# A change to a kernel

A Trainium2 kernel in raw Bass. Each change is traced through the code before it is run; then its result is given, and at the end why.

## The inputs

From the reference program:

~~~python
D_MODEL = 1024
BATCH = 1
SEQ = 256
DEPTH = 1
ATTN_HEADS = 8
ATTN_HEAD_DIM = 64
ATTN_WIDTH = ATTN_HEADS * ATTN_HEAD_DIM
MOBA_BLOCK = 256
MOBA_TOP_K = 3
Q_BLOCK = 128
MLSTM_HEADS = 4
MLSTM_HEAD_DIM = 128
MLSTM_WIDTH = MLSTM_HEADS * MLSTM_HEAD_DIM
MLSTM_CHUNK = 128
CONV_WIDTH = 4
FFN_HIDDEN = -(-8 * D_MODEL // (3 * 256)) * 256
NORM_EPS = 1e-6
IN_SPLITS = (ATTN_WIDTH, ATTN_WIDTH, ATTN_WIDTH,
             MLSTM_WIDTH, MLSTM_WIDTH, MLSTM_WIDTH, MLSTM_WIDTH,
             MLSTM_HEADS, MLSTM_HEADS, D_MODEL, D_MODEL)
IN_WIDTH = sum(IN_SPLITS)
kernel_name = 'hybrid_moba_mlstm_swiglu'
_drawn_inputs = setup_inputs
def setup_inputs(seed: int = 0) -> dict:
    key = jax.random.key(seed)
    ks = jax.random.split(key, 16)
    f32 = jnp.float32
    nrm = lambda k, shp: jax.random.normal(k, shp, f32)
    return {
        'x': nrm(ks[0], (BATCH, SEQ, D_MODEL)),
        'mix_norm_g': 1.0 + 0.02 * nrm(ks[1], (DEPTH, D_MODEL)),
        'w_in': nrm(ks[2], (DEPTH, D_MODEL, IN_WIDTH)) * D_MODEL ** -0.5,
        'conv_qk': nrm(ks[3], (DEPTH, CONV_WIDTH, 2 * MLSTM_WIDTH)) * CONV_WIDTH ** -0.5,
        'b_igate': 0.1 * nrm(ks[4], (DEPTH, MLSTM_HEADS)),
        'b_fgate': jnp.linspace(3.0, 6.0, MLSTM_HEADS, dtype=f32)[None, :] + 0.1 * nrm(ks[5], (DEPTH, MLSTM_HEADS)),
        'mlstm_norm_g': 1.0 + 0.02 * nrm(ks[6], (DEPTH, MLSTM_WIDTH)),
        'w_out_attn': nrm(ks[7], (DEPTH, ATTN_WIDTH, D_MODEL)) * ATTN_WIDTH ** -0.5,
        'w_out_mlstm': nrm(ks[8], (DEPTH, MLSTM_WIDTH, D_MODEL)) * MLSTM_WIDTH ** -0.5,
        'w_o': nrm(ks[9], (DEPTH, D_MODEL, D_MODEL)) * D_MODEL ** -0.5,
        'ffn_norm_g': 1.0 + 0.02 * nrm(ks[10], (DEPTH, D_MODEL)),
        'w_ffn_gate': nrm(ks[11], (DEPTH, D_MODEL, FFN_HIDDEN)) * D_MODEL ** -0.5,
        'w_ffn_up': nrm(ks[12], (DEPTH, D_MODEL, FFN_HIDDEN)) * D_MODEL ** -0.5,
        'w_ffn_down': nrm(ks[13], (DEPTH, FFN_HIDDEN, D_MODEL)) * FFN_HIDDEN ** -0.5,
        'final_norm_g': 1.0 + 0.02 * nrm(ks[14], (D_MODEL,)),
    }
def setup_inputs(seed=0):
    import zlib
    import numpy as np
    out = dict(_drawn_inputs(seed))
    spreads = {}
    factors = {'mix_norm_g': 2.738,
     'b_igate': 64.0,
     'mlstm_norm_g': 5.43,
     'ffn_norm_g': 4.402,
     'final_norm_g': 8.265}
    for name, (base, spread) in spreads.items():
        noise = np.random.default_rng([zlib.crc32(name.encode()), seed]).standard_normal(out[name].shape)
        drawn = base * np.exp(spread * noise) if base else spread * noise
        out[name] = jnp.asarray(drawn.astype(out[name].dtype))
    for name, factor in factors.items():
        out[name] = (out[name] * factor).astype(out[name].dtype)
    return out
~~~

## The kernel

This version passes the check below. Parts that the changes do not touch are left out, as marked.

~~~python
from contextlib import ExitStack
import concourse.bass as bass
from concourse import mybir
ALU = mybir.AluOpType
ACT = mybir.ActivationFunctionType
F32 = mybir.dt.float32
F32R = mybir.dt.float32r
BF16 = mybir.dt.bfloat16
P = 128
S = 256
T = S // P
D = 1024
KT = D // P
H_A, D_A = 8, 64
H_M, D_M = 4, 128
W_A, W_M = H_A * D_A, H_M * D_M
CONV = 4
F = 2816
EPS = 1e-6
MASKED = -1e30
LOWEST = -3.0e38
Q_A, K_A, V_A = 0, W_A, 2 * W_A
Q_M = 3 * W_A
K_M, V_M, O_M = Q_M + W_M, Q_M + 2 * W_M, Q_M + 3 * W_M
I_M = Q_M + 4 * W_M
G_A = I_M + 2 * H_M
G_M = G_A + D
CH = 2048
RAW = 3
RING = 6
BLOCKS = [Q_M, K_M, Q_A, K_A, V_A, V_M, O_M, G_A, G_A + 512, G_M, G_M + 512]
FEATURE_MAJOR = 4
GATES = 7
NB = len(BLOCKS)
C_OUT = 2 * NB
C_WO = C_OUT + 4
C_FFN = C_WO + 4
FG = F // 256
FIRST = 0
QUARTERS = tuple(slice(D // 4 * n, D // 4 * (n + 1)) for n in range(4))
HALVES = (slice(0, D // 2), slice(D // 2, D))
WARM = 23
AHEAD = 4
def slot_of(c):
    return c % RING
def build(nc, x, mix_norm_g, w_in, conv_qk, b_igate, b_fgate, mlstm_norm_g, w_out_attn,
# ... lines 47 to 53 left out
    gate_k = w_ffn_gate[0].rearrange("(k p) n -> p k n", p=P)
    up_k = w_ffn_up[0].rearrange("(k p) n -> p k n", p=P)
    down_k = w_ffn_down[0].rearrange("(k p) n -> p k n", p=P)
    with ExitStack() as ctx:
        def sb(name, shape, dt=F32):
            return ctx.enter_context(nc.sbuf_tensor(name, shape, dt))
        def sem(name):
            return ctx.enter_context(nc.semaphore(name))
        w_raw = sb("w_raw", [P, RAW, CH])
        w_hi = sb("w_hi", [P, RING, CH], F32R)
        w_lo = sb("w_lo", [P, RING, CH], F32R)
        hT = sb("hT", [P, KT, 2, S], F32R)
        hT_hi, hT_lo = hT[:, :, 0, :], hT[:, :, 1, :]
        yT_hi = sb("yT_hi", [P, 8, S], F32R)
        yT_lo = sb("yT_lo", [P, 8, S], F32R)
        x_sb = sb("x_sb", [P, T * D])
        region_a = sb("region_a", [P, T * D])
        region_b = sb("region_b", [P, T * D])
        v_att = sb("v_att", [P, T * W_A])
        v_ml = sb("v_ml", [P, T * H_M * (D_M + 1)])
        o_sb = sb("o_sb", [P, T * W_M])
        w_ml = sb("w_ml", [P, H_M * 384])
        pT = sb("pT", [P, 2, 384])
        alibi = sb("alibi", [P, H_A, 384], BF16)
        ident = sb("ident", [P, P])
# ... lines 79 to 102 left out
        hid = region_a[:, 0:1024].rearrange("p (s n) -> p s n", s=2)
        up_sum = region_a[:, 1024:2048].rearrange("p (s n) -> p s n", s=2)
# ... lines 105 to 124 left out
        pp = ctx.enter_context(nc.psum_tensor("pp", [P, 4, 512], F32))
        pa = ctx.enter_context(nc.psum_tensor("pa", [P, 4, 512], F32))
        xT = [pa[:, k % 4, k // 4 * S:(k // 4 + 1) * S] for k in range(KT)]
        def score_bank(p, e):
            return pa[:, 2 * (1 - p % 2) + e, :]
# ... lines 130 to 139 left out
        def conv_in(ft):
            return pp[:, ft, 0:S] if ft < 4 else k_in[:, ft - 4, :]
# ... lines 142 to 155 left out
        chunk_loaded = [sem(f"chunk_loaded{s}") for s in range(RAW)]
        hi_ready = sem("hi_ready")
        lo_ready = sem("lo_ready")
        chunk_used = sem("chunk_used")
# ... lines 160 to 175 left out
        normed = sem("normed")
# ... lines 177 to 184 left out
        turned = sem("turned")
        hT_hi_set = sem("hT_hi_set")
        hT_lo_set = sem("hT_lo_set")
# ... lines 188 to 236 left out
        silu_f_done = sem("silu_f_done")
        hid_turned = sem("hid_turned")
        gate_rest = sem("gate_rest")
        up_rest = sem("up_rest")
        gate_summed = sem("gate_summed")
        up_summed = sem("up_summed")
        prod_done = sem("prod_done")
        a_hi_set = sem("a_hi_set")
        a_lo_set = sem("a_lo_set")
# ... lines 246 to 257 left out
        def chunk_source(c):
# ... lines 259 to 269 left out
            return (gate_k, up_k)[c - C_FFN][:, :, 0:256]
        def as_source(ap, src):
            return ap.rearrange("p (k n) -> p k n", n=src.shape[-1])
        @block.sync
        def _(sp):
            def load(c, src):
                if c >= RAW:
                    sp.wait_ge(lo_ready, c - RAW + 1)
                if c == RAW:
                    sp.wait_ge(first_half_lo, 1)
                if c == 0:
                    sp.dma_start(as_source(w_raw[:, 0, 0:CH // 2], src), src[:, 0:2]).then_inc(first_half_loaded, 16)
                    sp.dma_start(as_source(w_raw[:, 0, CH // 2:CH], src), src[:, 2:4]).then_inc(chunk_loaded[0], 16)
                else:
                    sp.dma_start(as_source(w_raw[:, c % RAW, :], src), src).then_inc(chunk_loaded[c % RAW], 16)
            sp.dma_start(x_t[:, 0], x_d[:, 0]).then_inc(x_loaded[0], 16)
            sp.dma_start(x_t[:, 1], x_d[:, 1]).then_inc(x_loaded[1], 16)
            for c in range(C_FFN + 2):
                load(c, chunk_source(c))
# ... lines 289 to 302 left out
            with sp.Fori(0, (FG - 1) // 2) as i:
                for j in range(2):
                    c = C_FFN + 2 + 3 * j
                    srcs = (gate_k[:, :, bass.ds(i * 512 + 256 * (1 + j), 256)],
                            up_k[:, :, bass.ds(i * 512 + 256 * (1 + j), 256)],
                            down_k[:, bass.ds(i * 4 + 2 * j, 2), :])
                    for r, src in enumerate(srcs):
                        slot = (c + r) % RAW
                        sp.wait_ge(lo_ready, i * 6 + (c + r - RAW + 1))
                        n = 1024 if r == 2 else 256
                        sp.dma_start(w_raw[:, slot, :].rearrange("p (k n) -> p k n", n=n), src
                                     ).then_inc(chunk_loaded[slot], 16)
            c = C_FFN + 2 + 3 * (FG - 1)
            load(c, down_k[:, 2 * (FG - 1):2 * FG, :])
# ... lines 317 to 391 left out
        def _(act):
            def split_hi(c):
                act.wait_ge(chunk_loaded[c % RAW], 16 * (c // RAW + 1))
                if c >= RING:
                    act.wait_ge(chunk_used, c - RING + 1)
                nc.scalar.activation(w_hi[:, slot_of(c), :], w_raw[:, c % RAW, :], ACT.Copy).then_inc(hi_ready, 1)
# ... lines 398 to 437 left out
            def read_gate(b):
                n = b - GATES
                read_block(b, lambda t: (ra_t, rb_t)[n // 2][:, t, 512 * (n % 2):512 * (n % 2 + 1)], ACT.Sigmoid)
# ... lines 441 to 598 left out
            split_hi(C_FFN + 4)
            split_hi(C_FFN + 5)
            act.wait_ge(chunk_used, C_FFN + 2)
            nc.scalar.activation(hid[:, 0, :].rearrange("p (t n) -> p t n", t=T), pa[:, 2:4, 0:256], ACT.Silu
                                 ).then_inc(silu_f_done, 1)
            split_hi(C_FFN + 6)
            act.wait_ge(hid_turned, 1)
            nc.scalar.activation(yT_hi[:, 0:2, :], pp[:, 3, :].rearrange("p (f n) -> p f n", f=2), ACT.Copy
                                 ).then_inc(a_hi_set, 1)
            split_hi(C_FFN + 7)
            def hidden(i, g):
                def two(ap):
                    return ap[:, g % 2, :].rearrange("p (f n) -> p f n", f=2)
                act.wait_ge(chunk_used, i * 6 + (C_FFN + 3 * g))
                if i is not FIRST:
                    act.wait_ge(a_lo_set, i * 2 + (g - 1))
                nc.scalar.activation(two(hid), pa[:, 0:2, S:2 * S], ACT.Copy).then_inc(gate_rest, 1)
                act.wait_ge(chunk_used, i * 6 + (C_FFN + 3 * g + 1))
                nc.scalar.activation(two(up_sum), pa[:, 2:4, S:2 * S], ACT.Copy).then_inc(up_rest, 1)
                act.wait_ge(gate_summed, i * 2 + g)
                nc.scalar.activation(hid[:, g % 2, :], hid[:, g % 2, :], ACT.Silu).then_inc(silu_f_done, 1)
                act.wait_ge(prod_done, i * 2 + g + 1)
                if i is not FIRST:
                    act.wait_ge(chunk_used, i * 6 + (C_FFN + 3 * g - 1))
                nc.scalar.activation(yT_hi[:, 2 * (g % 2):2 * (g % 2) + 2, :],
                                     hid[:, g % 2, :].rearrange("p (f n) -> p f n", f=2), ACT.Copy
                                     ).then_inc(a_hi_set, 1)
            hidden(FIRST, 1)
            with act.Fori(1, (FG - 1) // 2) as i:
                for j in range(2):
                    c = C_FFN + 2 + 3 * j
                    for r in range(3):
                        act.wait_ge(chunk_loaded[(c + r) % RAW], i * 32 + 16 * ((c + r) // RAW + 1))
                        act.wait_ge(chunk_used, i * 6 + (c + r - RING + 1))
                        nc.scalar.activation(w_hi[:, slot_of(c + r), :], w_raw[:, (c + r) % RAW, :], ACT.Copy
                                             ).then_inc(hi_ready, 1)
                    hidden(i, j)
            split_hi(C_FFN + 2 + 3 * (FG - 1))
            hidden((FG - 1) // 2, 0)
# ... lines 638 to 662 left out
        def _(dve):
# ... lines 664 to 668 left out
            def split_lo(c):
                dve.wait_ge(hi_ready, c + 1)
                nc.vector.tensor_tensor(w_lo[:, slot_of(c), :], w_raw[:, c % RAW, :],
                                        w_hi[:, slot_of(c), :].bitcast(F32), ALU.subtract).then_inc(lo_ready, 1)
# ... lines 673 to 780 left out
            def residual(t, n, bank, done, value, ready):
                half = slice(512 * n, 512 * (n + 1))
                dve.wait_ge(done, value)
                nc.vector.tensor_tensor(x_t[:, t, half], bank, x_t[:, t, half], ALU.add).then_inc(ready, 1)
# ... lines 785 to 988 left out
            split_lo(C_FFN + 3)
            split_lo(C_FFN + 4)
            split_lo(C_FFN + 5)
            dve.wait_ge(silu_f_done, 1)
            dve.wait_ge(chunk_used, C_FFN + 2)
            first = hid[:, 0, :].rearrange("p (t n) -> p t n", t=T)
            nc.vector.tensor_tensor(first, pa[:, 2:4, 256:512], first, ALU.mult).then_inc(prod_done, 1)
            split_lo(C_FFN + 6)
            dve.wait_ge(a_hi_set, 1)
            nc.vector.tensor_tensor(yT_lo[:, 0:2, :], pp[:, 3, :].rearrange("p (f n) -> p f n", f=2),
                                    yT_hi[:, 0:2, :].bitcast(F32), ALU.subtract).then_inc(a_lo_set, 1)
            split_lo(C_FFN + 7)
            def hidden(i, g):
                def two(ap):
                    return ap[:, g % 2, :].rearrange("p (f n) -> p f n", f=2)
                dve.wait_ge(gate_rest, i * 2 + g)
                nc.vector.tensor_tensor(two(hid), pa[:, 0:2, 0:S], two(hid), ALU.add).then_inc(gate_summed, 1)
                dve.wait_ge(up_rest, i * 2 + g)
                nc.vector.tensor_tensor(two(up_sum), pa[:, 2:4, 0:S], two(up_sum), ALU.add).then_inc(up_summed, 1)
                dve.wait_ge(silu_f_done, i * 2 + g + 1)
                dve.wait_ge(up_summed, i * 2 + g)
                nc.vector.tensor_tensor(hid[:, g % 2, :], up_sum[:, g % 2, :], hid[:, g % 2, :], ALU.mult
                                        ).then_inc(prod_done, 1)
                dve.wait_ge(a_hi_set, i * 2 + g + 1)
                part = (slice(None), slice(2 * (g % 2), 2 * (g % 2) + 2), slice(None))
                nc.vector.tensor_tensor(yT_lo[part], hid[:, g % 2, :].rearrange("p (f n) -> p f n", f=2),
                                        yT_hi[part].bitcast(F32), ALU.subtract).then_inc(a_lo_set, 1)
            hidden(FIRST, 1)
            with dve.Fori(1, (FG - 1) // 2) as i:
                for j in range(2):
                    c = C_FFN + 2 + 3 * j
                    for r in range(3):
                        dve.wait_ge(hi_ready, i * 6 + (c + r + 1))
                        nc.vector.tensor_tensor(w_lo[:, slot_of(c + r), :], w_raw[:, (c + r) % RAW, :],
                                                w_hi[:, slot_of(c + r), :].bitcast(F32), ALU.subtract
                                                ).then_inc(lo_ready, 1)
                    hidden(i, j)
            split_lo(C_FFN + 2 + 3 * (FG - 1))
            hidden((FG - 1) // 2, 0)
# ... lines 1028 to 1061 left out
        def _(pe):
# ... lines 1063 to 1080 left out
            def token_product(o, aT_hi, aT_lo, k, t, w, s, start, stop):
                tok = slice(t * P, (t + 1) * P)
                mm(o, aT_hi[:, k, tok], w_hi[:, s, w], start=start, stop=False)
                mm(o, aT_lo[:, k, tok], w_hi[:, s, w], start=False, stop=False)
                return mm(o, aT_hi[:, k, tok], w_lo[:, s, w], start=False, stop=stop)
# ... lines 1086 to 1322 left out
            for t in range(T):
                tok = slice(t * P, (t + 1) * P)
                s = slot_of(C_FFN)
                pe.wait_ge(hT_lo_set, 14 + 2 * t)
                pe.wait_ge(lo_ready, C_FFN + 2)
                for k in range(KT):
                    w = (slice(None), slice(s, s + 2), slice(256 * k, 256 * (k + 1)))
                    o = pa[:, 2 + t, :]
# ... lines 1331 to 1333 left out
                    if t == 0 and k == 4:
                        turn(rb_t[:, 1], (pp[:, 0, :], pp[:, 1, :]), 2)
                if t == 1:
                    ins.then_inc(chunk_used, 2)
            def down(a, s, t, k, start, stop):
                for n in range(2):
                    ins = token_product(pp[:, 2 * t + n, :], yT_hi, yT_lo, 2 * a + k, t,
                                        slice(1024 * k + 512 * n, 1024 * k + 512 * (n + 1)), s, start, stop)
                return ins
            def group(i, g):
                start = i is FIRST and g == 1
                c = C_FFN + 3 * g - 1
                for r in range(2):
                    pe.wait_ge(lo_ready, i * 6 + (c + r + 1))
                    if not start:
                        pe.wait_ge((gate_summed, up_summed)[r], i * 2 + (g - 1))
                    elif r == 1:
                        pe.wait_ge(prod_done, 1)
                    split_chunk(c + r, pa[:, 2 * r:2 * r + 2, :]).then_inc(chunk_used, 1)
                    if start and r == 0:
                        pe.wait_ge(prod_done, 1)
                        for f in range(2):
                            for t in range(T):
                                ins = nc.tensor.transpose(
                                    pp[:, 3, f * S + t * P:f * S + (t + 1) * P],
                                    hid[:, 0, t * 256 + f * P:t * 256 + (f + 1) * P], ident[:, :])
                        ins.then_inc(hid_turned, 1)
                pe.wait_ge(lo_ready, i * 6 + (c + 3))
                pe.wait_ge(a_lo_set, i * 2 + g)
                for t in range(T):
                    for k in range(2):
                        ins = down((g - 1) % 2, slot_of(c + 2), t, k, start and k == 0, False)
                ins.then_inc(chunk_used, 1)
            group(FIRST, 1)
            group(FIRST, 2)
            with pe.Fori(1, (FG - 1) // 2) as i:
                group(i, 1)
                group(i, 2)
            c = C_FFN + 2 + 3 * (FG - 1)
            pe.wait_ge(lo_ready, c + 1)
            pe.wait_ge(a_lo_set, FG)
            for t in range(T):
                for o, start, cols in ((pp[:, 2 * t, :], False, HALVES[0]), (pp[:, 2 * t + 1, :], False, HALVES[1])
# ... lines 1377 to 1379 left out
                    for k in range(2):
                        ins = token_product(o, yT_hi, yT_lo, 2 * ((FG - 1) % 2) + k, t,
# ... lines 1382 to 1384 left out
_INS = ['x', 'mix_norm_g', 'w_in', 'conv_qk', 'b_igate', 'b_fgate', 'mlstm_norm_g', 'w_out_attn',
        'w_out_mlstm', 'w_o', 'ffn_norm_g', 'w_ffn_gate', 'w_ffn_up', 'w_ffn_down', 'final_norm_g']
def kernel(**inputs):
# ... lines 1388 to 1392 left out
    for name in _INS:
        a = np.ascontiguousarray(inputs[name])
        arrays[f"in_{name}"] = a
        args.append(nc.dram_tensor(f"in_{name}", a.shape, mybir.dt.from_np(a.dtype), kind="ExternalInput").ap())
    args.append(nc.dram_tensor("out_x", (1, S, D), F32, kind="ExternalOutput").ap())
# ... lines 1398 to 1400 left out
~~~

## The check

Each version is built for the chip and then run in the instruction-level simulator with its race detector on. The run must end, and the outputs must be finite and agree with the reference within bounds. A version can fail by a data race, a semaphore race, a deadlock, NaN or inf, wrong values, a read of memory that it has not written, or a refusal by the build. The simulator fills memory that was never written with NaN and refuses most reads of bytes that still belong to an earlier tile.

## Change 1, to the kernel above

~~~diff
--- before.py
+++ after.py
@@ -35,14 +35,48 @@
 C_OUT = 2 * NB
 C_WO = C_OUT + 4
 C_FFN = C_WO + 4
-FG = F // 256
-FIRST = 0
+SETS = 3
+PLAIN = 2 + SETS
+FORMS = ("B11", "T1", "dA", "T2", "B22", "dB", "T3", "B21", "dN", "T4", "NG", "NU")
+SUMS = ("T1", "T2", "T3", "T4")
 QUARTERS = tuple(slice(D // 4 * n, D // 4 * (n + 1)) for n in range(4))
 HALVES = (slice(0, D // 2), slice(D // 2, D))
 WARM = 23
 AHEAD = 4
 def slot_of(c):
     return c % RING
+def forms_of(p):
+    if p == SETS:
+        return ("dA", "dB", "dN")
+    return tuple(n for n in FORMS if p or n != "dB")
+def places():
+    at, c = {}, C_FFN + 4
+    for p in range(SETS + 1):
+        for name in forms_of(p):
+            at[p, name] = c
+            c += 1
+    return at
+def landings():
+    n = [(C_FFN + 4 - r + RAW - 1) // RAW for r in range(RAW)] + [0]
+    where = {}
+    a, b, c, d = 1, 2, 3, 0
+    for p in range(SETS + 1):
+        for name, buf in (("B11", a), ("B12", b), ("B22", c), ("dA", d), ("dB", a), ("B21", d), ("dN", b),
+                          ("NG", a), ("NU", c)):
+            if p == SETS and name not in ("dA", "dB", "dN") or p == 0 and name == "dB":
+                continue
+            if p == SETS:
+                buf = {"dA": a, "dB": b, "dN": c}[name]
+            n[buf] += 1
+            where[p, name] = (buf, 16 * n[buf])
+        a, b, c, d = d, b, a, c
+    return where
+AT = places()
+LANDED = landings()
+def set_column(p):
+    return 512 + 768 * p
+def plain_column(n):
+    return 256 * n if n < 2 else 1024 + 768 * (n - 2)
 def build(nc, x, mix_norm_g, w_in, conv_qk, b_igate, b_fgate, mlstm_norm_g, w_out_attn,
           w_out_mlstm, w_o, ffn_norm_g, w_ffn_gate, w_ffn_up, w_ffn_down, final_norm_g, out):
     x_d = x[0].rearrange("(t p) n -> p t n", p=P)
@@ -69,12 +103,19 @@
         x_sb = sb("x_sb", [P, T * D])
         region_a = sb("region_a", [P, T * D])
         region_b = sb("region_b", [P, T * D])
+        v_ml = sb("v_ml", [P, T * H_M * (D_M + 1)])
+        at_v_att = nc.sbuf_base
         v_att = sb("v_att", [P, T * W_A])
-        v_ml = sb("v_ml", [P, T * H_M * (D_M + 1)])
         o_sb = sb("o_sb", [P, T * W_M])
+        w_raw3 = nc.alloc_sbuf_tensor_at("w_raw3", [P, CH], F32, offset=at_v_att)
+        at_w_ml = nc.sbuf_base
         w_ml = sb("w_ml", [P, H_M * 384])
         pT = sb("pT", [P, 2, 384])
         alibi = sb("alibi", [P, H_A, 384], BF16)
+        sb("sums_end", [P, 256])
+        hS = nc.alloc_sbuf_tensor_at("hS", [P, 2, 4, 512], F32R, offset=at_w_ml)
+        assert nc.sbuf_base - at_w_ml == 2 * 4 * 512 * 4 and at_w_ml - at_v_att == CH * 4
+        hid_n = sb("hid_n", [P, 512])
         ident = sb("ident", [P, P])
         gcol = sb("gcol", [P, KT])
         vcol = sb("vcol", [P, 36])
@@ -100,8 +141,8 @@
         rb_t = region_b[:, :].rearrange("p (t n) -> p t n", t=T)
         qk_m = region_a[:, :].rearrange("p (f n) -> p f n", f=8)
         qk_a = region_b[:, :].rearrange("p (f n) -> p f n", f=8)
-        hid = region_a[:, 0:1024].rearrange("p (s n) -> p s n", s=2)
-        up_sum = region_a[:, 1024:2048].rearrange("p (s n) -> p s n", s=2)
+        gate0, up0, gate1, up1 = (region_a[:, 512 * n:512 * (n + 1)] for n in range(4))
+        sum1, sum2, sum4, sum3 = gate0, up0, gate1, up1
         k_in = x_sb[:, 0:4 * S].rearrange("p (f n) -> p f n", f=4)
         va = v_att[:, :].rearrange("p (t n) -> p t n", t=T)
         vm = v_ml[:, :].rearrange("p (t h n) -> p t h n", t=T, h=H_M)
@@ -137,6 +178,16 @@
                 return pa[:, 0:2, 2 * n:3 * n]
             return pa[:, (3, 0, 1)[h], 0:2 * n].rearrange("p (t n) -> p t n", t=T)
         va_first = pa[:, :, 384:512]
+        def raw_of(buf):
+            return w_raw3[:, :] if buf == RAW else w_raw[:, buf, :]
+        def form_raw(p, name):
+            if name in ("T1", "T2", "T4"):
+                return region_b[:, :]
+            return raw_of(LANDED[p, "B22" if name == "T3" else name][0])
+        def plain_banks(n):
+            return (pp if n == 1 else pa)[:, 2:4, :]
+        def plain_yT(n):
+            return 0 if n == 0 else 4
         def conv_in(ft):
             return pp[:, ft, 0:S] if ft < 4 else k_in[:, ft - 4, :]
         x_loaded = [sem(f"x_loaded{t}") for t in range(T)]
@@ -153,7 +204,7 @@
         gain_ffn_loaded = sem("gain_ffn_loaded")
         gain_fin_loaded = sem("gain_fin_loaded")
         x_reloaded = sem("x_reloaded")
-        chunk_loaded = [sem(f"chunk_loaded{s}") for s in range(RAW)]
+        chunk_loaded = [sem(f"chunk_loaded{s}") for s in range(RAW + 1)]
         hi_ready = sem("hi_ready")
         lo_ready = sem("lo_ready")
         chunk_used = sem("chunk_used")
@@ -234,15 +285,23 @@
         x2_ready = sem("x2_ready")
         x2_rest_square = sem("x2_rest_square")
         x2_meansq_set = sem("x2_meansq_set")
-        silu_f_done = sem("silu_f_done")
-        hid_turned = sem("hid_turned")
-        gate_rest = sem("gate_rest")
-        up_rest = sem("up_rest")
-        gate_summed = sem("gate_summed")
-        up_summed = sem("up_summed")
-        prod_done = sem("prod_done")
-        a_hi_set = sem("a_hi_set")
-        a_lo_set = sem("a_lo_set")
+        plain_silu = sem("plain_silu")
+        plain_prod = sem("plain_prod")
+        plain_turned = sem("plain_turned")
+        plain_hi_set = sem("plain_hi_set")
+        plain_lo_set = sem("plain_lo_set")
+        h_copied = sem("h_copied")
+        h_summed = sem("h_summed")
+        hS_hi_set = sem("hS_hi_set")
+        hS_lo_set = sem("hS_lo_set")
+        w_summed = sem("w_summed")
+        part_kept = sem("part_kept")
+        part_added = sem("part_added")
+        set_silu = sem("set_silu")
+        set_prod = sem("set_prod")
+        set_turned = sem("set_turned")
+        set_hi_set = sem("set_hi_set")
+        set_lo_set = sem("set_lo_set")
         ffn_out_done = sem("ffn_out_done")
         x3_done = [sem(f"x3_done{n}") for n in range(4)]
         x3_part_done = sem("x3_part_done")
@@ -267,7 +326,21 @@
             if c < C_FFN:
                 h, n = divmod(c - C_WO, 2)
                 return wo_k[:, 4 * h:4 * h + 4, 512 * n:512 * (n + 1)]
-            return (gate_k, up_k)[c - C_FFN][:, :, 0:256]
+            n, r = divmod(c - C_FFN, 2)
+            return (gate_k, up_k)[r][:, :, plain_column(n):plain_column(n) + 256]
+        def set_source(p, name):
+            if name in ("B11", "B12", "B21", "B22"):
+                half = slice(0, 4) if name in ("B11", "B12") else slice(4, 8)
+                return (gate_k if name in ("B11", "B21") else up_k)[:, half, set_column(p):set_column(p) + 512]
+            if name in ("NG", "NU"):
+                return (gate_k if name == "NG" else up_k)[:, :, plain_column(p + 2):plain_column(p + 2) + 256]
+            if name == "dN":
+                row = plain_column(p + 1)
+            elif p == 0:
+                row = plain_column(0)
+            else:
+                row = set_column(p - 1) + (256 if name == "dB" else 0)
+            return down_k[:, row // P:row // P + 2, :]
         def as_source(ap, src):
             return ap.rearrange("p (k n) -> p k n", n=src.shape[-1])
         @block.sync
@@ -284,7 +357,7 @@
                     sp.dma_start(as_source(w_raw[:, c % RAW, :], src), src).then_inc(chunk_loaded[c % RAW], 16)
             sp.dma_start(x_t[:, 0], x_d[:, 0]).then_inc(x_loaded[0], 16)
             sp.dma_start(x_t[:, 1], x_d[:, 1]).then_inc(x_loaded[1], 16)
-            for c in range(C_FFN + 2):
+            for c in range(C_FFN + 4):
                 load(c, chunk_source(c))
                 if c == 1:
                     with nc.allow_non_contiguous_dma(reason="four biases"):
@@ -300,20 +373,30 @@
                     sp.wait_ge(num_done, H_M)
                     sp.dma_start(gain_fin, final_norm_g.rearrange("(a n) -> a n", a=1).to_broadcast([P, D])
                                  ).then_inc(gain_fin_loaded, 16)
-            with sp.Fori(0, (FG - 1) // 2) as i:
-                for j in range(2):
-                    c = C_FFN + 2 + 3 * j
-                    srcs = (gate_k[:, :, bass.ds(i * 512 + 256 * (1 + j), 256)],
-                            up_k[:, :, bass.ds(i * 512 + 256 * (1 + j), 256)],
-                            down_k[:, bass.ds(i * 4 + 2 * j, 2), :])
-                    for r, src in enumerate(srcs):
-                        slot = (c + r) % RAW
-                        sp.wait_ge(lo_ready, i * 6 + (c + r - RAW + 1))
-                        n = 1024 if r == 2 else 256
-                        sp.dma_start(w_raw[:, slot, :].rearrange("p (k n) -> p k n", n=n), src
-                                     ).then_inc(chunk_loaded[slot], 16)
-            c = C_FFN + 2 + 3 * (FG - 1)
-            load(c, down_k[:, 2 * (FG - 1):2 * FG, :])
+            def load_form(p, name, done, value):
+                buf = LANDED[p, name][0]
+                src = set_source(p, name)
+                sp.wait_ge(done, value)
+                sp.dma_start(as_source(raw_of(buf), src), src).then_inc(chunk_loaded[buf], 16)
+            for p in range(SETS):
+                if p == 0:
+                    load_form(p, "B11", lo_ready, C_FFN + 2)
+                    load_form(p, "B12", lo_ready, C_FFN + 3)
+                    load_form(p, "B22", normed, 4)
+                    load_form(p, "dA", lo_ready, C_FFN + 4)
+                else:
+                    load_form(p, "B11", w_summed, 4 * p)
+                    load_form(p, "B12", lo_ready, AT[p - 1, "dN"] + 1)
+                    load_form(p, "B22", lo_ready, AT[p - 1, "NG"] + 1)
+                    load_form(p, "dA", lo_ready, AT[p - 1, "NU"] + 1)
+                    load_form(p, "dB", lo_ready, AT[p, "B11"] + 1)
+                load_form(p, "B21", lo_ready, AT[p, "dA"] + 1)
+                load_form(p, "dN", w_summed, 4 * p + 3)
+                load_form(p, "NG", lo_ready, AT[p, "dB" if p else "B11"] + 1)
+                load_form(p, "NU", lo_ready, AT[p, "T3"] + 1)
+            load_form(SETS, "dA", w_summed, 4 * SETS)
+            load_form(SETS, "dB", lo_ready, AT[SETS - 1, "dN"] + 1)
+            load_form(SETS, "dN", lo_ready, AT[SETS - 1, "NG"] + 1)
             for ready, t, h in ((out00_ready, 0, 0), (out01_ready, 0, 1), (out11_ready, 1, 1)):
                 sp.wait_ge(ready, 1)
                 sp.dma_start(out_d[:, t, HALVES[h]], rb_t[:, t, HALVES[h]]).then_inc(stored, 16)
@@ -596,45 +679,73 @@
             nc.scalar.activation(o_sb[:, 0:D // 4], x_t[:, 1, QUARTERS[2]], ACT.Square, scale=D ** -0.5,
                                  accum_out=sumsq[:, 7:8]).then_inc(sumsq_done, 1)
             turn_hi(7, 1, (pp[:, 0, :], pp[:, 1, :]))
-            split_hi(C_FFN + 4)
-            split_hi(C_FFN + 5)
-            act.wait_ge(chunk_used, C_FFN + 2)
-            nc.scalar.activation(hid[:, 0, :].rearrange("p (t n) -> p t n", t=T), pa[:, 2:4, 0:256], ACT.Silu
-                                 ).then_inc(silu_f_done, 1)
-            split_hi(C_FFN + 6)
-            act.wait_ge(hid_turned, 1)
-            nc.scalar.activation(yT_hi[:, 0:2, :], pp[:, 3, :].rearrange("p (f n) -> p f n", f=2), ACT.Copy
-                                 ).then_inc(a_hi_set, 1)
-            split_hi(C_FFN + 7)
-            def hidden(i, g):
-                def two(ap):
-                    return ap[:, g % 2, :].rearrange("p (f n) -> p f n", f=2)
-                act.wait_ge(chunk_used, i * 6 + (C_FFN + 3 * g))
-                if i is not FIRST:
-                    act.wait_ge(a_lo_set, i * 2 + (g - 1))
-                nc.scalar.activation(two(hid), pa[:, 0:2, S:2 * S], ACT.Copy).then_inc(gate_rest, 1)
-                act.wait_ge(chunk_used, i * 6 + (C_FFN + 3 * g + 1))
-                nc.scalar.activation(two(up_sum), pa[:, 2:4, S:2 * S], ACT.Copy).then_inc(up_rest, 1)
-                act.wait_ge(gate_summed, i * 2 + g)
-                nc.scalar.activation(hid[:, g % 2, :], hid[:, g % 2, :], ACT.Silu).then_inc(silu_f_done, 1)
-                act.wait_ge(prod_done, i * 2 + g + 1)
-                if i is not FIRST:
-                    act.wait_ge(chunk_used, i * 6 + (C_FFN + 3 * g - 1))
-                nc.scalar.activation(yT_hi[:, 2 * (g % 2):2 * (g % 2) + 2, :],
-                                     hid[:, g % 2, :].rearrange("p (f n) -> p f n", f=2), ACT.Copy
-                                     ).then_inc(a_hi_set, 1)
-            hidden(FIRST, 1)
-            with act.Fori(1, (FG - 1) // 2) as i:
-                for j in range(2):
-                    c = C_FFN + 2 + 3 * j
-                    for r in range(3):
-                        act.wait_ge(chunk_loaded[(c + r) % RAW], i * 32 + 16 * ((c + r) // RAW + 1))
-                        act.wait_ge(chunk_used, i * 6 + (c + r - RING + 1))
-                        nc.scalar.activation(w_hi[:, slot_of(c + r), :], w_raw[:, (c + r) % RAW, :], ACT.Copy
-                                             ).then_inc(hi_ready, 1)
-                    hidden(i, j)
-            split_hi(C_FFN + 2 + 3 * (FG - 1))
-            hidden((FG - 1) // 2, 0)
+            act.wait_ge(turned, 16)
+            nc.scalar.activation(sum2, pp[:, 1, :], ACT.Copy)
+            nc.scalar.activation(sum4, pa[:, 0, :], ACT.Copy).then_inc(h_copied, 1)
+            def form_hi(p, name):
+                c = AT[p, name]
+                if name in SUMS:
+                    act.wait_ge(w_summed, 4 * p + SUMS.index(name) + 1)
+                else:
+                    act.wait_ge(chunk_loaded[LANDED[p, name][0]], LANDED[p, name][1])
+                act.wait_ge(chunk_used, c - RING + 1)
+                nc.scalar.activation(w_hi[:, slot_of(c), :], form_raw(p, name), ACT.Copy).then_inc(hi_ready, 1)
+            def plain_gate(n, used):
+                act.wait_ge(chunk_used, used)
+                nc.scalar.activation(hid_n[:, :].rearrange("p (t n) -> p t n", t=T), plain_banks(n)[:, :, 0:256],
+                                     ACT.Silu).then_inc(plain_silu, 1)
+            def plain_hi(n):
+                act.wait_ge(plain_turned, n + 1)
+                f = plain_yT(n)
+                nc.scalar.activation(yT_hi[:, f:f + 2, :], pa[:, 3, :].rearrange("p (f n) -> p f n", f=2), ACT.Copy
+                                     ).then_inc(plain_hi_set, 1)
+            def keep(part, bank, used):
+                act.wait_ge(chunk_used, used)
+                nc.scalar.activation(part, pa[:, bank, :], ACT.Copy).then_inc(part_kept, 1)
+            form_hi(0, "B11")
+            act.wait_ge(h_summed, 4)
+            nc.scalar.activation(hS[:, 0, :, :].rearrange("p f n -> p (f n)"), region_a[:, :], ACT.Copy
+                                 ).then_inc(hS_hi_set, 1)
+            plain_gate(0, C_FFN + 2)
+            form_hi(0, "T1")
+            plain_hi(0)
+            form_hi(0, "dA")
+            form_hi(0, "T2")
+            plain_gate(1, C_FFN + 4)
+            form_hi(0, "B22")
+            form_hi(0, "T3")
+            following = {c - RING: form for form, c in AT.items()}
+            for p in range(SETS):
+                for name in forms_of(p):
+                    c = AT[p, name]
+                    if name == "B11":
+                        if p == 0:
+                            act.wait_ge(hS_lo_set, 1)
+                        keep(gate0, 0, c + 1)
+                    elif name == "T1":
+                        keep(up1, 1, c + 1)
+                    elif name == "T2":
+                        keep(up0, 0, c + 1)
+                    elif name == "T3":
+                        plain_hi(p + 1)
+                    elif name == "T4":
+                        act.wait_ge(chunk_used, c + 1)
+                        nc.scalar.activation(gate1, pa[:, 0, :], ACT.Silu).then_inc(set_silu, 1)
+                    elif name == "NG":
+                        act.wait_ge(set_turned, p + 1)
+                        nc.scalar.activation(yT_hi[:, 0:4, :],
+                                             pa[:, 0:2, :].rearrange("p b (f n) -> p (b f) n", f=2), ACT.Copy
+                                             ).then_inc(set_hi_set, 1)
+                    elif name == "NU":
+                        plain_gate(p + 2, c + 1)
+                        if c - 1 in following:
+                            form_hi(*following[c - 1])
+                    if name != "NG" and c in following:
+                        form_hi(*following[c])
+                    if name == "B21":
+                        act.wait_ge(part_added, 3 * p + 3)
+                        nc.scalar.activation(gate0, gate0, ACT.Silu).then_inc(set_silu, 1)
+            plain_hi(PLAIN - 1)
             def out_square(n, ready, cols):
                 act.wait_ge(ready, 1)
                 if n:
@@ -986,45 +1097,106 @@
                                            op0=ALU.add, op1=ALU.add).then_inc(x2_meansq_set, 1)
             norm(3, gain_ffn)
             turn_lo(7, 1, (pp[:, 0, :], pp[:, 1, :]))
+            dve.wait_ge(h_copied, 1)
+            nc.vector.tensor_tensor(sum1, pp[:, 0, :], sum2, ALU.add).then_inc(h_summed, 1)
+            nc.vector.tensor_tensor(sum3, sum4, pp[:, 0, :], ALU.subtract).then_inc(h_summed, 1)
+            dve.wait_ge(h_summed, 1)
+            nc.vector.tensor_tensor(sum2, sum1, sum4, ALU.subtract).then_inc(h_summed, 1)
+            dve.wait_ge(h_summed, 3)
+            nc.vector.tensor_tensor(sum4, pa[:, 1, :], sum2, ALU.subtract).then_inc(h_summed, 1)
             split_lo(C_FFN + 3)
-            split_lo(C_FFN + 4)
-            split_lo(C_FFN + 5)
-            dve.wait_ge(silu_f_done, 1)
-            dve.wait_ge(chunk_used, C_FFN + 2)
-            first = hid[:, 0, :].rearrange("p (t n) -> p t n", t=T)
-            nc.vector.tensor_tensor(first, pa[:, 2:4, 256:512], first, ALU.mult).then_inc(prod_done, 1)
-            split_lo(C_FFN + 6)
-            dve.wait_ge(a_hi_set, 1)
-            nc.vector.tensor_tensor(yT_lo[:, 0:2, :], pp[:, 3, :].rearrange("p (f n) -> p f n", f=2),
-                                    yT_hi[:, 0:2, :].bitcast(F32), ALU.subtract).then_inc(a_lo_set, 1)
-            split_lo(C_FFN + 7)
-            def hidden(i, g):
-                def two(ap):
-                    return ap[:, g % 2, :].rearrange("p (f n) -> p f n", f=2)
-                dve.wait_ge(gate_rest, i * 2 + g)
-                nc.vector.tensor_tensor(two(hid), pa[:, 0:2, 0:S], two(hid), ALU.add).then_inc(gate_summed, 1)
-                dve.wait_ge(up_rest, i * 2 + g)
-                nc.vector.tensor_tensor(two(up_sum), pa[:, 2:4, 0:S], two(up_sum), ALU.add).then_inc(up_summed, 1)
-                dve.wait_ge(silu_f_done, i * 2 + g + 1)
-                dve.wait_ge(up_summed, i * 2 + g)
-                nc.vector.tensor_tensor(hid[:, g % 2, :], up_sum[:, g % 2, :], hid[:, g % 2, :], ALU.mult
-                                        ).then_inc(prod_done, 1)
-                dve.wait_ge(a_hi_set, i * 2 + g + 1)
-                part = (slice(None), slice(2 * (g % 2), 2 * (g % 2) + 2), slice(None))
-                nc.vector.tensor_tensor(yT_lo[part], hid[:, g % 2, :].rearrange("p (f n) -> p f n", f=2),
-                                        yT_hi[part].bitcast(F32), ALU.subtract).then_inc(a_lo_set, 1)
-            hidden(FIRST, 1)
-            with dve.Fori(1, (FG - 1) // 2) as i:
-                for j in range(2):
-                    c = C_FFN + 2 + 3 * j
-                    for r in range(3):
-                        dve.wait_ge(hi_ready, i * 6 + (c + r + 1))
-                        nc.vector.tensor_tensor(w_lo[:, slot_of(c + r), :], w_raw[:, (c + r) % RAW, :],
-                                                w_hi[:, slot_of(c + r), :].bitcast(F32), ALU.subtract
-                                                ).then_inc(lo_ready, 1)
-                    hidden(i, j)
-            split_lo(C_FFN + 2 + 3 * (FG - 1))
-            hidden((FG - 1) // 2, 0)
+            def form_lo(p, name):
+                c = AT[p, name]
+                dve.wait_ge(hi_ready, c + 1)
+                nc.vector.tensor_tensor(w_lo[:, slot_of(c), :], form_raw(p, name),
+                                        w_hi[:, slot_of(c), :].bitcast(F32), ALU.subtract).then_inc(lo_ready, 1)
+            def form_sum(p, name):
+                first, second = {"T1": ("B12", "B11"), "T2": ("B22", "T1"), "T3": ("B22", "B12"),
+                                 "T4": ("B21", "T2")}[name]
+                dve.wait_ge(chunk_loaded[LANDED[p, first][0]], LANDED[p, first][1])
+                if name == "T1":
+                    dve.wait_ge(chunk_loaded[LANDED[p, "B11"][0]], LANDED[p, "B11"][1])
+                elif name == "T2":
+                    dve.wait_ge(w_summed, 4 * p + 1)
+                elif name == "T4":
+                    dve.wait_ge(w_summed, 4 * p + 2)
+                with_ = region_b[:, :] if second in SUMS else raw_of(LANDED[p, second][0])
+                nc.vector.tensor_tensor(form_raw(p, name), raw_of(LANDED[p, first][0]), with_, ALU.subtract
+                                        ).then_inc(w_summed, 1)
+            def plain_product(n):
+                dve.wait_ge(plain_silu, n + 1)
+                hid = hid_n[:, :].rearrange("p (t n) -> p t n", t=T)
+                nc.vector.tensor_tensor(hid, plain_banks(n)[:, :, 256:512], hid, ALU.mult).then_inc(plain_prod, 1)
+            def plain_lo(n):
+                dve.wait_ge(plain_hi_set, n + 1)
+                f = plain_yT(n)
+                nc.vector.tensor_tensor(yT_lo[:, f:f + 2, :], pa[:, 3, :].rearrange("p (f n) -> p f n", f=2),
+                                        yT_hi[:, f:f + 2, :].bitcast(F32), ALU.subtract).then_inc(plain_lo_set, 1)
+            def add_part(part, bank, used, kept):
+                dve.wait_ge(chunk_used, used)
+                dve.wait_ge(part_kept, kept)
+                nc.vector.tensor_tensor(part, pa[:, bank, :], part, ALU.add).then_inc(part_added, 1)
+            form_sum(0, "T1")
+            form_lo(0, "B11")
+            plain_product(0)
+            form_lo(0, "T1")
+            plain_lo(0)
+            dve.wait_ge(hS_hi_set, 1)
+            nc.vector.tensor_tensor(hS[:, 1, :, :].rearrange("p f n -> p (f n)"), region_a[:, :],
+                                    hS[:, 0, :, :].rearrange("p f n -> p (f n)").bitcast(F32), ALU.subtract
+                                    ).then_inc(hS_lo_set, 1)
+            form_sum(0, "T2")
+            form_lo(0, "dA")
+            plain_product(1)
+            form_lo(0, "T2")
+            form_lo(0, "B22")
+            form_sum(0, "T3")
+            form_lo(0, "T3")
+            following = {c - RING: form for form, c in AT.items()}
+            def next_lo(c):
+                if c not in following:
+                    return
+                p, name = following[c]
+                form_lo(p, name)
+                if name == "T1":
+                    form_sum(p, "T2")
+                elif name == "B22":
+                    form_sum(p, "T3")
+                elif name == "B21":
+                    form_sum(p, "T4")
+            for p in range(SETS):
+                for name in forms_of(p):
+                    c = AT[p, name]
+                    if name == "B22":
+                        add_part(up0, 1, c + 1, 3 * p + 3)
+                        if p == 0:
+                            form_sum(1, "T1")
+                    elif name == "dB" and p + 1 < SETS:
+                        form_sum(p + 1, "T1")
+                    elif name == "T3":
+                        plain_lo(p + 1)
+                        add_part(up1, 0, c + 1, 3 * p + 2)
+                    elif name == "B21":
+                        add_part(gate0, 1, c + 1, 3 * p + 1)
+                    elif name == "dN":
+                        dve.wait_ge(set_silu, 2 * p + 1)
+                        dve.wait_ge(part_added, 3 * p + 1)
+                        nc.vector.tensor_tensor(gate0, gate0, up0, ALU.mult).then_inc(set_prod, 1)
+                    elif name == "T4":
+                        dve.wait_ge(set_silu, 2 * p + 2)
+                        dve.wait_ge(part_added, 3 * p + 2)
+                        nc.vector.tensor_tensor(gate1, gate1, up1, ALU.mult).then_inc(set_prod, 1)
+                    elif name == "NG":
+                        dve.wait_ge(set_hi_set, p + 1)
+                        nc.vector.tensor_tensor(yT_lo[:, 0:4, :],
+                                                pa[:, 0:2, :].rearrange("p b (f n) -> p (b f) n", f=2),
+                                                yT_hi[:, 0:4, :].bitcast(F32), ALU.subtract).then_inc(set_lo_set, 1)
+                    elif name == "NU":
+                        plain_product(p + 2)
+                        next_lo(c - 1)
+                    if name != "NG":
+                        next_lo(c)
+            plain_lo(PLAIN - 1)
             dve.wait_ge(gain_fin_loaded, 16)
             residual(0, 0, pp[:, 0, :], ffn_out_done, 1, x3_done[0])
             dve.wait_ge(x3_done[0], 1)
@@ -1320,65 +1492,114 @@
                             ins.then_inc(chunk_used, 1)
                         elif h == 1:
                             ins.then_inc(wo_half, 1)
-            for t in range(T):
+            def plain(n, c, t):
                 tok = slice(t * P, (t + 1) * P)
-                s = slot_of(C_FFN)
-                pe.wait_ge(hT_lo_set, 14 + 2 * t)
-                pe.wait_ge(lo_ready, C_FFN + 2)
+                s = slot_of(c)
+                if n == 0:
+                    pe.wait_ge(hT_lo_set, 14 + 2 * t)
+                elif n > 2:
+                    pe.wait_ge(plain_lo_set, n)
+                pe.wait_ge(lo_ready, c + 2)
+                o = plain_banks(n)[:, t, :]
                 for k in range(KT):
                     w = (slice(None), slice(s, s + 2), slice(256 * k, 256 * (k + 1)))
-                    o = pa[:, 2 + t, :]
                     mm(o, hT_hi[:, k, tok], w_hi[w], start=(k == 0), stop=False)
                     mm(o, hT_lo[:, k, tok], w_hi[w], start=False, stop=False)
                     ins = mm(o, hT_hi[:, k, tok], w_lo[w], start=False, stop=(k == KT - 1))
-                    if t == 0 and k == 4:
+                    if n == 0 and t == 0 and k == 4:
                         turn(rb_t[:, 1], (pp[:, 0, :], pp[:, 1, :]), 2)
                 if t == 1:
                     ins.then_inc(chunk_used, 2)
-            def down(a, s, t, k, start, stop):
-                for n in range(2):
-                    ins = token_product(pp[:, 2 * t + n, :], yT_hi, yT_lo, 2 * a + k, t,
-                                        slice(1024 * k + 512 * n, 1024 * k + 512 * (n + 1)), s, start, stop)
-                return ins
-            def group(i, g):
-                start = i is FIRST and g == 1
-                c = C_FFN + 3 * g - 1
-                for r in range(2):
-                    pe.wait_ge(lo_ready, i * 6 + (c + r + 1))
-                    if not start:
-                        pe.wait_ge((gate_summed, up_summed)[r], i * 2 + (g - 1))
-                    elif r == 1:
-                        pe.wait_ge(prod_done, 1)
-                    split_chunk(c + r, pa[:, 2 * r:2 * r + 2, :]).then_inc(chunk_used, 1)
-                    if start and r == 0:
-                        pe.wait_ge(prod_done, 1)
-                        for f in range(2):
-                            for t in range(T):
-                                ins = nc.tensor.transpose(
-                                    pp[:, 3, f * S + t * P:f * S + (t + 1) * P],
-                                    hid[:, 0, t * 256 + f * P:t * 256 + (f + 1) * P], ident[:, :])
-                        ins.then_inc(hid_turned, 1)
-                pe.wait_ge(lo_ready, i * 6 + (c + 3))
-                pe.wait_ge(a_lo_set, i * 2 + g)
+            def plain_turn(n):
+                pe.wait_ge(plain_prod, n + 1)
+                for f in range(2):
+                    for t in range(T):
+                        ins = nc.tensor.transpose(pa[:, 3, f * S + t * P:f * S + (t + 1) * P],
+                                                  hid_n[:, t * 256 + f * P:t * 256 + (f + 1) * P], ident[:, :])
+                ins.then_inc(plain_turned, 1)
+            def set_turn(p):
+                pe.wait_ge(set_prod, 2 * p + 2)
+                for f in range(4):
+                    for t, part in enumerate((gate0, gate1)):
+                        ins = nc.tensor.transpose(pa[:, f // 2, (f % 2) * S + t * P:(f % 2) * S + (t + 1) * P],
+                                                  part[:, f * P:(f + 1) * P], ident[:, :])
+                ins.then_inc(set_turned, 1)
+            def down(c, y, start=False):
+                pe.wait_ge(lo_ready, c + 1)
                 for t in range(T):
                     for k in range(2):
-                        ins = down((g - 1) % 2, slot_of(c + 2), t, k, start and k == 0, False)
+                        for n in range(2):
+                            ins = token_product(pp[:, 2 * t + n, :], yT_hi, yT_lo, y + k, t,
+                                                slice(1024 * k + 512 * n, 1024 * k + 512 * (n + 1)), slot_of(c),
+                                                start and k == 0, False)
                 ins.then_inc(chunk_used, 1)
-            group(FIRST, 1)
-            group(FIRST, 2)
-            with pe.Fori(1, (FG - 1) // 2) as i:
-                group(i, 1)
-                group(i, 2)
-            c = C_FFN + 2 + 3 * (FG - 1)
+            def product(p, name, bank, a_hi, a_lo, start):
+                c = AT[p, name]
+                s = slot_of(c)
+                pe.wait_ge(lo_ready, c + 1)
+                o = pa[:, bank, :]
+                for k in range(4):
+                    w = slice(512 * k, 512 * (k + 1))
+                    mm(o, a_hi[:, k, :], w_hi[:, s, w], start=(start and k == 0), stop=False, skip_group_check=True)
+                    mm(o, a_lo[:, k, :], w_hi[:, s, w], start=False, stop=False, skip_group_check=True)
+                    ins = mm(o, a_hi[:, k, :], w_lo[:, s, w], start=False, stop=(k == 3), skip_group_check=True)
+                ins.then_inc(chunk_used, 1)
+            def quarter(t, h):
+                return tuple(part[:, 4 * h:4 * h + 4, t * P:(t + 1) * P] for part in (hT_hi, hT_lo))
+            def summed(n):
+                return tuple(hS[:, r, n, :].rearrange("p (k n) -> p k n", k=4) for r in range(2))
+            plain(0, C_FFN, 0)
+            plain(0, C_FFN, 1)
+            plain(1, C_FFN + 2, 0)
+            plain_turn(0)
+            plain(1, C_FFN + 2, 1)
+            for p in range(SETS):
+                if p == 0:
+                    pe.wait_ge(h_summed, 4)
+                else:
+                    pe.wait_ge(set_lo_set, p)
+                product(p, "B11", 0, *quarter(0, 0), True)
+                if p == 0:
+                    pe.wait_ge(hS_lo_set, 1)
+                else:
+                    pe.wait_ge(part_added, 3 * p)
+                product(p, "T1", 1, *summed(0), True)
+                if p == 0:
+                    pe.wait_ge(plain_lo_set, 1)
+                    pe.wait_ge(plain_prod, 2)
+                down(AT[p, "dA"], 0, p == 0)
+                pe.wait_ge(part_kept, 3 * p + 1)
+                product(p, "T2", 0, *summed(1), False)
+                pe.wait_ge(part_kept, 3 * p + 2)
+                product(p, "B22", 1, *summed(2), False)
+                if p:
+                    down(AT[p, "dB"], 2)
+                pe.wait_ge(part_kept, 3 * p + 3)
+                product(p, "T3", 0, *summed(3), False)
+                plain_turn(p + 1)
+                pe.wait_ge(part_added, 3 * p + 1)
+                product(p, "B21", 1, *quarter(0, 1), True)
+                pe.wait_ge(plain_lo_set, p + 2)
+                down(AT[p, "dN"], 4)
+                pe.wait_ge(part_added, 3 * p + 2)
+                product(p, "T4", 0, *quarter(1, 1), False)
+                plain(p + 2, AT[p, "NG"], 0)
+                set_turn(p)
+                plain(p + 2, AT[p, "NG"], 1)
+            pe.wait_ge(set_lo_set, SETS)
+            down(AT[SETS, "dA"], 0)
+            plain_turn(PLAIN - 1)
+            down(AT[SETS, "dB"], 2)
+            c = AT[SETS, "dN"]
             pe.wait_ge(lo_ready, c + 1)
-            pe.wait_ge(a_lo_set, FG)
+            pe.wait_ge(plain_lo_set, PLAIN)
             for t in range(T):
                 for o, start, cols in ((pp[:, 2 * t, :], False, HALVES[0]), (pp[:, 2 * t + 1, :], False, HALVES[1])
                                        ) if t == 0 else (
                         (pp[:, 2, :], False, HALVES[0]), (pp[:, 3, 0:256], False, QUARTERS[2]),
                         (pa[:, 0, 0:256], True, QUARTERS[3])):
                     for k in range(2):
-                        ins = token_product(o, yT_hi, yT_lo, 2 * ((FG - 1) % 2) + k, t,
+                        ins = token_product(o, yT_hi, yT_lo, 4 + k, t,
                                             slice(1024 * k + cols.start, 1024 * k + cols.stop), slot_of(c),
                                             start and k == 0, k == 1)
                     ins.then_inc(ffn_out_done, 1)
~~~

### Trace

1. The diff in order.
 - Constants: SETS=3, PLAIN=5, `places`, `landings`, column helpers.
 - SBUF: `v_ml` moves, `w_raw3` overlays `v_att`+`o_sb`, `hS` overlays `w_ml`/`pT`/`alibi`/`sums_end`, and `hid_n` is new. `region_a` becomes gate0, up0, gate1, up1.
 - Helpers `form_raw`, `plain_banks`, `plain_yT`; a fourth `chunk_loaded`; new FFN semaphores.
 - SP: four plain chunks, then `load_form` instead of the loop.
 - ACT: operand copies, `form_hi`, `keep`, plain and set activations.
 - DVE: operand sums, `form_sum`, `form_lo`, `add_part`, products.
 - PE: `plain`, `product`, `down`, transposes, final `down`.

2. Numbers. C_FFN=30. Set 0: B11 34, T1 35, dA 36, T2 37, B22 38, T3 39, B21 40, dN 41, T4 42, NG 43, NU 44. Set 1 runs 45..56, set 2 57..68, and the tail is 69, 70, 71. NG is 43, 55, 67, all slot 1, so `slice(s, s + 2)` never wraps. Columns: plain 0, 256, 1024, 1792, 2560; sets 512, 1280, 2048. The last plain group ends at 2816=F, so every column is covered once.

3. Space. `v_att`+`o_sb` is 4096+4096=8192=CH*4. `w_ml` 6144, `pT` 3072, `alibi` 6144 and `sums_end` 1024 make 16384, the size of `hS`. Both assertions hold. Growth is 3072 bytes. Printed large tensors come to about 211 KB, but hidden declarations and the builder's limit prevent a total.

4. Do old owners of the overlays outlive the new writers? `w_raw3` is first loaded after `normed` 4. The printed `o_sb` square supplies sumsq 7 ahead of `norm(3, gain_ffn)`. `hS` is written after `h_summed` 4, long after the mixer. Where `gain_fin` lives is not printed, so nothing is concluded about it.

5. Landings. The first 34 chunks give counts 12, 11, 11, 0. Set 0 uses buffers a,b,c,d=1,2,3,0: B11 192, B12 192, B22 16, dA 208, B21 224, dN 208, NG 208, NU 32. Set 1 uses 0,2,1,3; set 2 uses 3,2,0,1; the tail uses 1,2,3. SP issues in the counted order.

6. Is a raw buffer reloaded while still read?
 - NG reuses B11's buffer after `lo_ready` 35. `form_sum(0, "T1")` precedes `form_lo(0, "B11")` on DVE's FIFO.
 - dN reuses B12's buffer after `w_summed` 3, the last sum reading it.
 - NU waits for T3's low part. T3 is built in B22's buffer after `form_lo` B22.
 - B11(1) waits `w_summed` 4, which follows B21's low part and T4's sum.
 - dB(1) waits `lo_ready` 46; T1(1)'s sum was issued earlier, at B22(0).
 - Set 2 has T1(2)'s sum at dB(1), c=50, before `form_lo` B11(2) at key 51. The tail waits on `w_summed` 12, `lo_ready` 66 and 68.
 Each load also follows a consumer of that semaphore's previous increment.

7. `region_b` holds T1, then T2, then T4. T2's sum follows `form_lo` T1; T4's follows `form_lo` B21, later than T2's low part. T1(1) comes at B22(0), after T4(0)'s low part at key 36. In set 1, T4's low part is key 48, before 50. Each `form_lo` has waited `hi_ready`, so ACT's read is complete too. The `w_summed` order is T1,T2,T3,T4 per set.

8. Arithmetic. ACT copies A22 from pp[1] and A11 from pa[0]. DVE forms sum1=A21+A22, sum3=A11-A21, sum2=sum1-A11, sum4=A12-sum2, with waits on `h_summed` 1 and 3. The flat order in `hS` is sum1,sum2,sum4,sum3, matching T1,T2,B22,T3. Bank 0 holds P1, then P1+P6, then plus P7; bank 1 holds P5, then P5+P3. up0 becomes P1+P6+P5+P3, up1 P1+P6+P7+P5, gate0 P1+P2. T4=B21-T2 makes the final bank-0 addition correctly signed. These are Winograd's four quarters.

9. PSUM accumulation. `product` starts B11, T1 and B21 with True; T2, B22, T3 and T4 with False. No other matmul touches their banks in between, so the written bits stay set. By the Trainium skill's PSUM page a later matmul without `first_mm` then accumulates, and `stop` has no effect on the bits. `mm`'s signature is not printed, so acceptance of `skip_group_check` cannot be traced.

10. Bank hand-over in set p. T2 waits `part_kept` 3p+1, B22 3p+2, T3 3p+3; B21 waits `part_added` 3p+1 and T4 3p+2. ACT's keeps run gate0, up1, up0; DVE's adds run up0, up1, gate0. Next B11 waits `set_lo_set`. `set_turn` waits both products, issued on DVE after the gate0 add. Bank 3's turns wait on `plain_prod` and the prior `plain_lo_set`; `plain(1)` uses pp banks 2 and 3, and the first `down` waits `plain_prod` 2. Values for p=0,1,2 match.

11. Do ACT and DVE read one bank together before the sets? After `turn_hi(7, 1, ...)`, ACT waits only `turned` 16 and reads pp[1] for sum2, while DVE may be in `turn_lo(7, ...)`. The PSUM page counts read against read as a collision. Both helpers' bodies are left out, including which bank is last and what they wait for. The later DVE sums are ordered by `h_copied`. This point stays open, though no bytes are overwritten.

12. SBUF reuse. `hid_n` is rewritten by `plain_gate(1)` after `plain_hi(0)` saw `plain_turned` 1; later gates likewise. gate0's first keep waits `hS_lo_set`. Later keeps follow B11(p), issued after the prior `set_turn` and its `set_lo_set`. yT rows 0:4 are rewritten after `set_turned`, a PE completion later than dA and dB; matmuls complete in program order. Rows 4:6 likewise use `plain_turned`. `down` rows match: 0, then set_column(p-1) and +256, and 2560 last.

13. Deadlock. In the prelude ACT needs `chunk_used` 33 for B22 and 34 for T3. `plain(1)` supplies 34 after `plain_turn(0)`, whose product needs only `plain_gate(0)`. In set 0, T1(1)'s sum needs B11 and B12 of set 1: `w_summed` 4 comes at key 34, `lo_ready` 42 at key 35, both before c=38. In set 1 the same sum needs keys 46 and 47 before 50. At NG both engines defer key 43 until NU, and form order stays 49, 50. ACT's T1(1) conversion at B21(0) needs `w_summed` 5, given at B22(0) independently of that ACT step. In the tail, keys 63, 64 and 65 request 69, 70 and 71, and the loads are released earlier. PE's last wait, `plain_lo_set` 5, comes from the final `plain_lo`.

14. Weighing. Counts, accumulation, rotation and columns close on printed lines, which forecasts a pass. The riskiest new accesses are the rotated raw buffers, closed by `w_summed` and `lo_ready` waits behind the sums. The remaining doubt is the early bank-1 read pair of step 11, then hidden space and alias declarations. Neither is shown as a certain fault.

Verdict before the run: it passes the check (chance of passing: 69 in 100).

### Result

The version failed with a data race.

~~~text
PsumBankConflict: PSUM bank conflict (core 0): DVE READ(pp) and the earlier Activation READ(pp) both use PSUM bank 1, partitions 0-31, and nothing orders them: the earlier instruction is Activation instruction #141 and engine DVE is only synchronized with Activation instructions through #140.
Prior Instruction I-552 : ACT Activation wait:S[turned]>=16 out=[dt.float32@region_a_set+512:[[2048, 128], [1, 512]]] in=[dt.float32@pp_set+512:[[2048, 128], [1, 512]], 0, 1, 0] func=ActivationFunctionType.Copy 
Current Instruction I-1190 : DVE TensorTensor wait:S[hT_hi_set]>=16 out=[dt.float32r@hT_set+2432:[[4096, 128], [512, 4], [1, 128]]] in=[dt.float32@pp_set+512:[[2048, 128], [1, 512]], dt.float32@hT_set+2176:[[4096, 128], [512, 4], [1, 128]]] op=AluOpType.subtract  update:S[hT_lo_set]++1
~~~

## Trying a fix

Step 11 found this pair: Activation #141 is the `sum2` copy of `pp[:, 1, :]`, and the DVE read is the last subtraction of `turn_lo(7, ...)`. Both wait only for earlier work. The copy must wait for `hT_lo_set` 16, the count that `plain` takes as final.

~~~diff
--- before.py
+++ after.py
@@ -681,4 +681,5 @@
             turn_hi(7, 1, (pp[:, 0, :], pp[:, 1, :]))
             act.wait_ge(turned, 16)
+            act.wait_ge(hT_lo_set, 16)
             nc.scalar.activation(sum2, pp[:, 1, :], ACT.Copy)
             nc.scalar.activation(sum4, pa[:, 0, :], ACT.Copy).then_inc(h_copied, 1)
~~~

Once `hT_lo_set` is 16, every earlier DVE read, of `pp` and of `pa[:, 0, :]`, is over before ACT copies either bank; DVE's sums already wait for `h_copied`. No cycle arises: that subtraction needs only `hT_hi_set` 16, likely supplied by the earlier `turn_hi(7, ...)`. Later bank readers are ordered by `plain_silu`, `plain_hi_set`, `part_kept` and `set_hi_set`. Rounding of the combined operands and hidden owners of the overlaid space remain the main risks. Chance of passing: 78 in 100.

The patched version failed with a data race.

~~~text
RaceCondition: Single-core race (core 0)
WRITE(region_b) without proper synchronization with prior op READ(region_b) which is DVE instruction #272, but this WRITE is only synchronized with DVE instructions through #271.
Prior Instruction I-1237 : DVE TensorTensor wait:S[hi_ready]>=43 out=[dt.float32r@w_lo_set:[[12288, 128], [1, 2048]]] in=[dt.float32@region_b_set:[[2048, 128], [1, 2048]], dt.float32@w_hi_set:[[12288, 128], [1, 2048]]] op=AluOpType.subtract  update:S[lo_ready]++1
Current Instruction I-1245 : DVE TensorTensor wait:S[chunk_loaded0]>=240 out=[dt.float32@region_b_set:[[2048, 128], [1, 2048]]] in=[dt.float32@w_raw_set+4096:[[6144, 128], [1, 2048]], dt.float32@w_raw_set:[[6144, 128], [1, 2048]]] op=AluOpType.subtract  update:S[w_summed]++1
~~~

### A second try, on top of the first

The bank conflict of the first try is gone, and a race that it hid now shows. DVE #272 is `form_lo(0, "T4")`: it waits `hi_ready` 43 and reads `region_b`. I-1245 is `form_sum(1, "T1")`, which overwrites `region_b`. `form_sum` makes T1 wait only for its two loads; B12's load followed `lo_ready` 42, the low part of dN, #271. The T4 read is count 43, so step 7's reliance on issue order falls short. T1 of set 2 has the same gap: its B12 load covers 54, T4's low part is 55. T2, T3 and T4 also overwrite what an earlier low part read. Every sum has to wait for that read, so one table in `form_sum` serves all callers.

~~~diff
--- before.py
+++ after.py
@@ -1122,4 +1122,7 @@
                 elif name == "T4":
                     dve.wait_ge(w_summed, 4 * p + 2)
+                before = {"T1": (p - 1, "T4"), "T2": (p, "T1"), "T3": (p, "B22"), "T4": (p, "T2")}[name]
+                if before in AT:
+                    dve.wait_ge(lo_ready, AT[before] + 1)
                 with_ = region_b[:, :] if second in SUMS else raw_of(LANDED[p, second][0])
                 nc.vector.tensor_tensor(form_raw(p, name), raw_of(LANDED[p, first][0]), with_, ALU.subtract
~~~

T1 now waits `lo_ready` 43 in set 1 and 55 in set 2, the counts of the reads it overwrites; set 0's T1 has no earlier sum and gains no wait. Each awaited low part stands earlier in DVE's own stream, so no cycle arises. Raw-buffer reloads and rewrites of `yT_hi` close on their own waits. What remains is the numerical bound and the code that the run had not reached. Chance of passing: 77 in 100.

The patched version passed the check.

The pass confirms both orders in the simulator; the patched version was not run on a chip. The patch cures the faults and keeps the change, giving up the overlap of ACT's two copies with the end of `turn_lo(7, ...)`. "Every sum has to wait" is too wide: the first try's run got past T2, T3 and T4 of set 0. Their added waits were not tested alone.

## Why change 1 failed

The Trainium skill's PSUM page decides the first fault: two engines may not access one bank and quadrant at once, reads included. It measured such ScalarE and VectorE pairs on trn2 ending in status 1004 with mostly wrong reader data, so a chip is harmed whenever these reads overlap, which is likely; not run on a chip. Before the change ACT issued `split_hi(C_FFN + 4)` there and did not reread `pp[1]`.

The second fault's rule is the check's: issue order on DVE alone did not order T1's overwrite of `region_b` behind the earlier low part's read; a counted wait that covers that read did. The runs do not show that a chip would go wrong there: DVE issues NG's low part and the `add_part` of `up0` between the two. Before the change the low parts here read `w_raw`, which SP's DMA reloaded only after a `lo_ready` wait.

The trace in hindsight. Step 11 reached the right pair and the right rule but closed with "This point stays open", and step 14 then forecast a pass. It left the question to the hidden bodies of `turn_hi` and `turn_lo`. The printed lines pointed to the fault, although the line that counts `turned` to 16 is left out. Both calls pass `pp[:, 1, :]`; the diff changes neither helper; and the new copy stands after `turn_hi`, so an increment inside `turn_hi` cannot cover it. That "no bytes are overwritten" is true but does not excuse a bank conflict.

Step 7 rested the reuse of `region_b` on DVE issue order: "T1(1) comes at B22(0), after T4(0)'s low part at key 36". The order of issue is right, but the check did not accept it. The wait for B12's load stops one low part short, a count that the printed lines give. Steps 6 and 7 lean on the same order for T2, T3 and T4; the first try's run reached set 1 without an objection to those of set 0, and the patched version orders them as well.

To carry over. When a change adds a PSUM access beside another engine's access to the same bank and partition quadrant, reads against reads included, find a semaphore that orders the two in one direction. An unchanged helper's wait on an increment issued before the new instruction cannot cover it. When an engine overwrites bytes that it read earlier, issue order alone may not satisfy this check, so look for a wait whose count reaches that read.
